# A change to a kernel

A Trainium2 kernel in raw Bass. Each change is traced through the code before it is run; then its result is given, and at the end why.

## The inputs

From the reference program:

~~~python
D_MODEL = 1024
BATCH = 1
SEQ = 256
DEPTH = 1
MEM_LEN = 256
SSM_WIDTH = 512
SSM_GROUP = 16
SSM_GROUPS = SSM_WIDTH // SSM_GROUP
SSM_STATE = 64
DSA_HEADS = 8
DSA_HEAD_DIM = 64
IDX_HEADS = 4
IDX_DIM = 64
IDX_TOPK_MAX = 256
Q_BLOCK = 128
MEM_HEADS = 4
MEM_HEAD_DIM = 128
N_BRANCHES = 3
ROPE_THETA = 10000.0
N_GROUPS = 4
EXPERTS_PER_GROUP = 8
N_EXPERTS = N_GROUPS * EXPERTS_PER_GROUP
TOP_K_EXPERTS = 2
EXPERT_FF = 512
EPS = 1e-6
IN_SPLITS = (SSM_WIDTH, DSA_HEADS * DSA_HEAD_DIM, DSA_HEAD_DIM, DSA_HEAD_DIM, IDX_HEADS * IDX_DIM, IDX_DIM, IDX_HEADS, MEM_HEADS * MEM_HEAD_DIM, N_BRANCHES * D_MODEL)
IN_COLS = sum(IN_SPLITS)
F32 = jnp.float32
DEPTH_2 = 2
SWA_HEADS = 8
SWA_KV_HEADS = 2
SWA_HEAD_DIM = 64
SWA_WINDOW = 128
SWA_BLOCK = 128
GLA_HEADS = 4
GLA_DK = D_MODEL // 2 // GLA_HEADS
GLA_DV = D_MODEL // GLA_HEADS
GLA_GATE_RANK = 16
GLA_TAU = 16.0
GLA_CHUNK = 64
D_FF = 2816
SWA_Q_W = SWA_HEADS * SWA_HEAD_DIM
SWA_KV_W = SWA_KV_HEADS * SWA_HEAD_DIM
def setup_inputs(seed=0):
    out = dict(first_inputs(seed))
    for name, value in second_inputs(seed + 1).items():
        if name != "x":
            out[name + "_2"] = value
    return out
def setup_inputs(seed=0):
    import zlib
    import numpy as np
    out = dict(_drawn_inputs(seed))
    spreads = {}
    factors = {'g_mem': 2.828,
     'lam_re': 8.0,
     'g_q': 3.005,
     'g_k': 4.494,
     'g_qm': 4.674,
     'g_km': 3.171,
     'b_group': 3.103,
     'b_expert': 3.42,
     'ffn1_norm_2': 4.233,
     'mix_norm_2': 3.057,
     'swa_q_norm_2': 8.0,
     'swa_k_norm_2': 8.0,
     'swa_sinks_2': 4.661,
     'gla_gate_bias_2': 2.988,
     'gla_out_norm_2': 6.419,
     'ffn2_norm_2': 5.13}
    for name, (base, spread) in spreads.items():
        noise = np.random.default_rng([zlib.crc32(name.encode()), seed]).standard_normal(out[name].shape)
        drawn = base * np.exp(spread * noise) if base else spread * noise
        out[name] = __import__('jax').numpy.asarray(drawn.astype(out[name].dtype))
    for name, factor in factors.items():
        out[name] = (out[name] * factor).astype(out[name].dtype)
    return out
~~~

## The kernel

This version passes the check below. Parts that the changes do not touch are left out, as marked.

~~~python
from contextlib import ExitStack
import numpy as np
import concourse.bass as bass
from concourse import mybir
F32 = mybir.dt.float32
F32R = mybir.dt.float32r
BF16 = mybir.dt.bfloat16
I32 = mybir.dt.int32
ALU = mybir.AluOpType
ACT = mybir.ActivationFunctionType
AX = mybir.AxisListType.X
P = 128
D = 1024
KB = D // P
SEQ = 256
NT = SEQ // P
# ... lines 17 to 22 left out
SSM_TILES = 16
EXPERTS = 32
GROUPS = 4
EXPERT_FF = 512
SLOTS = 32
SIDES = P // SLOTS
EXTRA_TILES = (2 * SEQ) // (SLOTS + 1)
TILES = EXPERTS + EXTRA_TILES
LAST = TILES - 1
LATE_AT = [3 * i + 4 for i in range(EXTRA_TILES - 1)] + [LAST - 1]
SLOTS_OF = [*range(LAST - 1), LAST, LAST - 1]
FIXED_AT = [q for q in range(TILES) if q not in LATE_AT]
GROUP_TILES = 4
PIECES = 2
TILE_GROUPS = -(-TILES // GROUP_TILES)
PAIRS = -(-TILES // 2)
RING = 9
LAYERS = 2
FF2 = 2816
CHUNK_FF = 512
FULL_CHUNKS = FF2 // CHUNK_FF
TAIL_FF = FF2 - FULL_CHUNKS * CHUNK_FF
GLA_CHUNK = 64
TOPK = SEQ // 4
RAW = 3
SPLIT = 4
PRE_RAW = 5
UNIT = 2048
# ... lines 51 to 57 stand in the diff
IN2 = dict(qa=(0, 512), kva=(512, 256), qb=(768, 512), kb=(1280, 512), vb=(1792, 1024),
           rb=(2816, 1024), glr=(3840, 16), ga=(3856, 1024), gb=(4880, 1024))
SIGNALS = ("meansq rstd rows gained turned_hi turned ssm_act ssm_vec ssm_params ssm_weights trig angle rope_angle "
           "rope_trig u_rows scanned rotated mixed gate_rows gelu_in gelu evacuated heads heads_turned values "
           "relued maxed exped probs probs_turned branch gates residual route_in route silu hidden "
           "hidden_turned masks places spots tables normed picked gathered gated "
           "expert_turned spread out_hi out_split scattered gate_ln decay decay_exp decayed gk_turned masked state columns").split()
class Order:
    def __init__(self):
        self.n, self.at, self.open, self.per = 0, {}, [], {}
    def event(self, name, by=1):
        assert name not in self.at, name
        self.at[name] = (self.n, tuple(x for x, _ in self.open))
        self.n += by
    def begin(self, loop):
        self.open.append((loop, self.n))
    def end(self, trips):
        loop, start = self.open.pop()
        self.per[loop] = self.n - start
        self.n = start + self.per[loop] * trips
    def number(self, name, regs):
        n, loops = self.at[name]
        for x in loops:
            n = regs[x] * self.per[x] + n
        return n
class Tally:
    def __init__(self):
        self.n, self.open = 0, []
    def next(self):
        self.n += 1
        return self.value()
# ... lines 89 to 95 left out
    def end(self, trips):
        _, per, start = self.open.pop()
# ... lines 98 to 110 left out
def plan():
    units, shape, tiles = Order(), {}, Order()
    marks = {s: Order() for s in SIGNALS}
    banks, fills, bank_of = [Order() for _ in range(8)], [], {}
# ... lines 115 to 117 left out
    def fill(name, b):
        banks[b].event(name)
        bank_of[name] = b
        fills.append(name)
    def begin(loop):
        units.begin(loop)
        tiles.begin(loop)
        for b in (*banks, *marks.values()):
            b.begin(loop)
    def end(trips):
        units.end(trips)
        tiles.end(trips)
        for b in (*banks, *marks.values()):
            b.end(trips)
    def mark(signal, *events):
        for e in events:
            marks[signal].event(e)
    def turn(tag, into, rows=False, gained=True, stats=True, split=True):
        parts = [(tag, hh, t) for hh in range(2) for t in range(2)]
        if rows:
            mark("rows", *parts)
        if gained and split:
            mark("gained", *parts)
        if split:
            mark("turned_hi", *parts)
        mark("turned", *parts)
        if stats:
            mark("rstd", tag)
        for b, (_, hh, t) in zip(into, parts):
            fill((tag + "T", hh, t), b)
    def panel(name, w=512, halves=2):
        for kh in range(halves):
            unit((name, kh), 4, w)
    turn("x", (0, 1, 2, 3), split=False)
# ... lines 152 to 159 stand in the diff
    mark("angle", 0, 1, 2, 3)
    mark("rope_angle", 0); mark("rope_trig", 0)
    mark("u_rows", 0, 1)
    mark("scanned", *range(SSM_TILES)); mark("rotated", *range(SSM_TILES)); mark("mixed", *range(SSM_TILES))
    mark("gelu_in", 0, 1); mark("gelu", 0, 1)
    mark("gate_rows", "hi")
    mark("meansq", "heads1"); mark("rstd", "heads1")
    mark("evacuated", *((n, t) for n in SCAN_PANELS for t in range(2)))
    mark("evacuated", ("glu", 0), ("glu", 1))
    mark("heads", "ik", "dq", "dk", "mq", "mk")
    for n in SCAN_PANELS:
        panel(n, IN1[n][1] if n in IN1 else 512)
    for h in range(2):
        fill(("y", h), 6 + h)
    for T in range(SSM_TILES):
        fill(("bu", T), T % 4)
    for n in SCAN_PANELS:
        for t in range(2):
            fill((n, t), 4 + t)
    for c in range(6):
        unit((("gate", c), 0), 4, 512)
        if c == 1:
            unit(("glu", 0), 4, 512)
        unit((("gate", c), 1), 4, 512)
        for t in range(2):
            fill(("gate", c, t), 4 + 2 * (c % 2) + t)
    small_bank = [0]
    def small(name):
# ... lines 188 to 243 left out
    for b, (hh, t) in enumerate((hh, t) for hh in range(2) for t in range(2)):
# ... lines 245 to 414 left out
def bass_hybrid_moe_then_swa_gla(nc, A, out):
    units, unit_shape, banks, bank_of, marks, tiles = plan()
    unit_names = list(units.at)
    PRE_UNITS = unit_names.index((("wo", 1), 1)) + 1
    with ExitStack() as ctx:
        def sbuf(name, shape, dt=F32):
            return ctx.enter_context(nc.sbuf_tensor(name, shape, dt))
        def semaphore(name):
# ... lines 423 to 446 left out
        xn = sbuf("xn", [P, NT, D])
# ... lines 448 to 450 left out
        at_W, W = placed("W", [P, W_SIZE])
# ... lines 452 to 493 left out
        o = 0
        o_q = o; q_sb = area(o, 2, 512); o += 1024
        o_kvi = o; kvi = area(o, 2, 452); o += 904
        o_qm = o; qm_sb = area(o, 2, 512); o += 1024
        o_km = o; km_sb = area(o, 2, 512); o += 1024
        vm_sb = area(o, 2, 512); o += 1024
        rope1 = area(o, 2, 2, 64); o += 256
        pos_row = area(o, SEQ); o += 256
        head_rows = area(o, SEQ + 384 + 32)
        t_row = area(o, SEQ); o += 256
        g_q1 = area(o, 64); g_k1 = area(o + 64, 64); g_qm1 = area(o + 128, P); g_km1 = area(o + 256, P); o += 384
        inv_freq = area(o, 32); o += 32
        base1 = o
        cos_t = area(o, SSM_TILES, SEQ); o_cos = o; o += 4096
        sin_t = area(o, SSM_TILES, SEQ); o_sin = o; o += 4096
        bb = area(o, 2, 4, P); o += 1024
        cc = area(o, 2, SSM_TILES, 32); o += 1024
        o_scan = o
        s_rot = area(o, 2, 2, SEQ); o += 1024
        o += 512
        par = area(o, 12, SSM_TILES); o += 192
        u_f = area(o, 4, SEQ); u_flat = area(o, 1024); o += 1024
        junk_mem = area(o_cos + 3072, 1024)
        rope_tmp = area(o, 2, 64); o += 128
        assert o <= W_SIZE, o
        pos_row_i = area(o_kvi, SEQ).bitcast(I32)
        bn = area(o_q, 2, SSM_TILES, 32)
        cc_minus = area(o_scan + 1024, SSM_TILES, 32)
        rrow1 = area(o_qm, SEQ)
# ... lines 523 to 529 stand in the diff
        kT = area(o + 11264, 4, SEQ)
        o_late = o + 12288
        branch_hi = [a_hi[:, 0:4], a_hi[:, 4:8], a_lo[:, 0:4]]
        key_bias = xn[:, 1, 0:2 * SEQ].rearrange("p (t s) -> p t s", s=SEQ)
        index_T = s_out.rearrange("p a b s -> p (a b) s")[:, 0:3]
        vpad = area(o_q + 512, 2, 2, P)
        o_P = o; probs = area(o, 8, SEQ); o += 2048
        relu = area(o_P, 4, 2, SEQ)
        o_pT = o; probsT = area(o, 2, 8, P); o += 2048
        isc = [area(o_pT, SEQ), area(o_late, SEQ)]
        allow = [area(o_pT + SEQ, SEQ), area(o_late + SEQ, SEQ)]
        top8 = inv_freq[:, 0:8]
        scrb1 = area(o_pT + 512, 1024)
        kdup = area(o_pT + 1536, 2, 2, P)
        scr1 = xn[:, 0, :]
        gated = area(o_P, 512)
        assert o <= W_SIZE, o
        o_tables = KB * SEQ
        o_gain = o_P + 512
        o_spread = o_gain + D
        o_hid = o_spread + 512
        o_free = o_hid + 512
        o_units = W_SIZE - 3 * UNIT
        assert o_free + 2 * UNIT <= o_units
        h_full = area(0, KB, SEQ)
        packed_rows = [area(KB * P * i, KB, GROUP_TILES, SLOTS) for i in range(2)]
        junk_f = area(o_spread, D)
        sil_e, hid_e = (area(o_hid + P * i, P) for i in range(2))
        hidT = [area(o_hid + P * i, SIDES, SLOTS) for i in (2, 3)]
# ... lines 559 to 582 left out
        before = area(o, P); o += P
# ... lines 584 to 637 left out
        probs2 = xn[:, :, :].rearrange("p a (h s) -> p (a h) s", s=SEQ)
        etmp = xn[:, 0, :].rearrange("p (a b) -> p a b", b=SEQ)
        kuT = xn[:, 1, :].rearrange("p (a b) -> p a b", b=SEQ)
# ... lines 641 to 647 left out
        bank_freed = [semaphore(f"bank_freed{b}") for b in range(8)]
# ... lines 649 to 667 left out
        mem_loaded = semaphore("mem_loaded")
# ... lines 669 to 678 left out
        vector_step = semaphore("vector_step")
# ... lines 680 to 729 left out
        def unit_source(name, regs):
# ... lines 731 to 757 left out
            if isinstance(n0, tuple):
                kind, c = n0
                if kind == "gate":
                    return rows(A["w_in"][0], n1, IN1["gate"][0] + 512 * c)
# ... lines 762 to 785 left out
        def _(sp):
# ... lines 787 to 805 left out
            gates_used = units.at[(("gate", 5), 1)][0] + 1
# ... lines 807 to 872 left out
        def _(pe):
# ... lines 874 to 880 left out
            def fill(ins, name):
                ins.then_inc(bank_filled[bank_of[name]], 1)
# ... lines 883 to 886 left out
            def released(m):
                if unsignalled:
                    unsignalled.pop()
# ... lines 890 to 962 left out
            def scan_piece(n, kh, t):
                lhs, name = m_full if n in ("km", "vm") else a_full, (n, kh)
                if kh == 0:
                    bank((n, t))
                if t == 0:
                    raw_unit(name)
                w, b, dst = unit_shape[name][1], E.pre_view(name), ps[:, bank_of[(n, t)], :]
                if n == "km":
                    pe.wait_ge(done["turned"], nth("turned", ("mem", kh, t)))
                for k in range(4):
                    m = product(dst[:, 0:w], lhs[:, 4 * kh + k, t * P:t * P + P], b[:, k, :], start=kh == k == 0,
                                stop=kh == 1 and k == 3)
                if t == 1:
                    unit_done()
                if kh == 1:
                    fill(m, (n, t))
# ... lines 979 to 1037 left out
            def turn_part(tag, hh, t, src):
                turn_blocks((tag + "T", hh, t), [src[:, t, (4 * hh + j) * P:(4 * hh + j + 1) * P] for j in range(4)])
            def turn_rows(tag, src=xn):
                for hh in range(2):
                    for t in range(2):
                        pe.wait_ge(done["rows"], nth("rows", (tag, hh, t)))
                        turn_part(tag, hh, t, src)
            def turn_half(tag, hh, signal, event, src=x_sb):
                for t in range(2):
                    pe.wait_ge(done[signal], nth(signal, (event, hh, t)))
                    turn_part(tag, hh, t, src)
            def turn_residual(tag, event):
                for hh in range(2):
                    for t in range(2):
                        pe.wait_ge(done["residual"], nth("residual", (event, hh, t)))
                        turn_part(tag, hh, t, x_sb)
            def roots_as_row(tag):
                dst = bank(("rrow", tag))
                pe.wait_ge(done["rstd"], nth("rstd", tag))
                for t in range(2):
                    m = pe.matmul(dst[:, t * P:t * P + P], r_of[tag][:, t:t + 1].broadcast_to([P, P]), ident,
                                  start=True, stop=True)
                fill(m, ("rrow", tag))
            pe.wait_ge(const_loaded, 16)
            pe.wait_ge(zeroed, 1)
            pe.wait_ge(x_loaded, 16)
            for hh in range(2):
                for t in range(2):
# ... lines 1066 to 1078 stand in the diff
            def read_out(pair):
                tiles_ = (2 * pair, 2 * pair + 1)
                pe.wait_ge(done["rotated"], nth("rotated", tiles_[1]))
                terms = ((cc[:, 1], 0, 0), (cc_minus, 0, 1), (cc[:, 0], 1, 0), (cc[:, 1], 1, 1))
                for i, (c_, trig, part) in enumerate(terms):
                    for T in tiles_:
                        r, j = 32 * (T % 4), T // 4
                        o_ = y_dst[j // 2][r:r + 32, (j % 2) * SEQ:(j % 2) * SEQ + SEQ]
                        m = pe.matmul(o_, c_[:, T, :], s_outs[T % 3][:, trig, part], start=i == 0, stop=i == 3,
                                      skip_group_check=True, tile_position=(0, r))
                        if i == 3:
                            m.then_inc(done["mixed"], 1)
            def drive(pair):
                tiles_ = (2 * pair, 2 * pair + 1)
                dst = [bank(("bu", T)) for T in tiles_]
                for i in range(2):
                    for T, d_ in zip(tiles_, dst):
                        r, j = 32 * (T % 4), T // 4
                        m = pe.matmul(d_[:, i * SEQ:i * SEQ + SEQ], bb[r:r + 32, i, j, :], u_f[r:r + 32, j, :],
# ... lines 1098 to 1104 stand in the diff
                if T % 2 == 0 and 2 <= T < SSM_TILES - 2:
                    drive(T // 2 + 1)
                scan_piece(*pieces.pop(0))
                if T % 2 == 1 and T >= 3:
                    read_out((T - 3) // 2)
                for _ in range(PIECES_WAITING.get(T, 0)):
                    scan_piece(*pieces.pop(0))
            assert not pieces
            def gate(c, between=None):
                rows_panel(halves(("gate", c)), [("gate", c, t) for t in range(2)], (g_hi, g_lo), between=between)
            def last_read_out():
                read_out(SSM_TILES // 2 - 1)
                for h in range(2):
                    close(("y", h), y_dst[h], 96, SEQ)
            def scores(tag, t, pairs, q_of, k_of):
                rows = half_rows if pairs == 4 else whole_rows
                rows([(tag, "S", t, p) for p in range(pairs)],
                     lambda j, p: q_of(2 * p + j, t), lambda j, p: k_of(2 * p + j))
            def turn_probs(tag, t, pairs, p_src):
                pe.wait_ge(done["probs"], nth("probs", (tag, t)))
                for p in range(pairs):
                    turn_blocks((tag, "PT", t, p), [p_src[:, 2 * p + j, s_ * P:s_ * P + P]
                                                    for j in range(2) for s_ in range(2)])
            def attended(tag, t, pairs, v_of, pT):
                dst = bank((tag, "O", t))
                for i in range(4):
                    heads = [i] if pairs == 2 else [2 * i, 2 * i + 1]
                    pe.wait_ge(done["probs_turned"], nth("probs_turned", (tag, t, heads[-1] // 2)))
# ... lines 1133 to 1165 left out
            gate(0, between=last_read_out)
# ... lines 1167 to 1169 left out
            gate(1, between=index_scores)
# ... lines 1171 to 1175 left out
            gate(2, between=first_scores)
            gate(3)
            turn_probs("dsa", 0, 4, probs)
            dsa_scores(1)
            gate(4)
# ... lines 1181 to 1185 left out
            gate(5)
# ... lines 1187 to 1222 left out
            for t in range(2):
                pe.wait_ge(done["residual"], nth("residual", ("wo", 1, t)))
                turn_part("f", 1, t, x_sb)
# ... lines 1226 to 1294 left out
            def gather(g, i):
                dst = bank(("G", g, i))
                for j in range(4):
                    kb = 4 * i + j
                    for t in range(2):
                        m = pe.matmul(dst[:, j * P:j * P + P], xn[:, t, kb * P:kb * P + P], pick[:, t, :],
                                      start=t == j == 0, stop=t == 1 and j == 3, skip_group_check=True)
                fill(m, ("G", g, i))
            def first_gather(i, t):
                dst = bank(("G", 0, i)) if t == 0 else ps[:, bank_of[("G", 0, i)], :]
                for j in range(4):
                    kb = 4 * i + j
                    m = pe.matmul(dst[:, j * P:j * P + P], xn[:, t, kb * P:kb * P + P], pick[:, t, :],
# ... lines 1308 to 1454 left out
            def residual_of_layer(event, hh, back):
                for t in range(2):
                    pe.wait_ge(done["residual"], nth("residual", (event, hh, t)) - back)
                    turn_part("n1", hh, t, x_sb)
# ... lines 1459 to 1462 left out
            for l in range(LAYERS):
# ... lines 1464 to 1583 left out
                for c in range(2):
                    rows_panel([("pa", c)], [("pa", c, t) for t in range(2)], (y_hi[:, 0], y_lo[:, 0]))
                    turn_half("o", c, "rows", "o", xn)
# ... lines 1587 to 1597 left out
        def _(act):
# ... lines 1599 to 1607 left out
            act.dma_start(xn[:, :, :], A["mem"].rearrange("a (t p) d -> p (a t) d", p=P)).then_inc(mem_loaded, 16)
# ... lines 1609 to 1621 left out
            def minus(name):
                n0 = units.at[name][0]
                hi_, lo_ = E.cast_halves(name)
                j = CAST_UNITS.index(name)
                act.wait_ge(cast_loaded[j % CAST_SLOTS], j // CAST_SLOTS * 16 + 16)
                act.wait_ge(unit_used, n0 + 1 - PRE_RAW)
                act.activation(lo_, hi_.bitcast(F32), ACT.Copy, scale=-1.0).then_inc(negated, 1)
# ... lines 1629 to 1686 left out
                act.wait_ge(scalar_step, step.next())
                act.activation(sin_t[:, s_], sin_t[:, s_], ACT.Sin, scale=6.283185).then_inc(done["trig"], 1)
                act.wait_ge(done["trig"], nth("trig", g))
            act.wait_ge(c_loaded, 16)
            act.activation(cc[:, 1], cc[:, 1], ACT.Copy, scale=-1.0).then_inc(scalar_step, 1)
            act.wait_ge(scalar_step, step.next())
            tables(0)
            act.wait_ge(mem_loaded, 16)
            stats("mem", xn, junk_mem)
            act.wait_ge(done["ssm_params"], nth("ssm_params", "b"))
            act.activation(cc_minus, cc[:, 0], ACT.Copy, scale=-1.0).then_inc(scalar_step, 1)
            act.wait_ge(scalar_step, step.next())
            for i in range(2):
                copy_out(("ssmT", i), i, bb[:, i].rearrange("p j s -> p (j s)"), signal="ssm_weights")
            for i, (n, dst, w) in enumerate((("km", km_sb, 512), ("vm", vm_sb, 512), ("kvi", kvi, 452), ("q", q_sb, 512),
                                             ("qm", qm_sb, 512))):
                if i == 0:
                    tables(1)
                for t in range(2):
                    copy_out((n, t), (n, t), dst[:, t, 0:w], lambda p_: p_[:, 0:w],
                             scale=r_of["mem" if n in ("km", "vm") else "x"][:, t:t + 1])
                if i in (1, 2):
                    tables(1 + i)
                if i == 1:
                    act.wait_ge(unit_used, E.unit_value(("vm", 1)) + 1)
                    act.wait_ge(done["turned"], nth("turned", ("x", 1, 1)))
                    act.activation(g_hi, a_full[:, :, :], ACT.Copy).then_inc(done["gate_rows"], 1)
                    act.wait_ge(done["gate_rows"], nth("gate_rows", "hi"))
# ... lines 1715 to 1724 stand in the diff
            r32 = lambda i: rope_tmp[:, i].rearrange("p (t d) -> p t d", d=32)
            act.activation(rope1[:, 0, :, 0:32], r32(1), ACT.Sin, scale=-1.0, bias=half_pi).then_inc(scalar_step, 1)
            act.wait_ge(scalar_step, step.next())
            act.activation(rope1[:, 0, :, 32:64], r32(1), ACT.Sin, scale=-1.0, bias=half_pi).then_inc(scalar_step, 1)
            act.wait_ge(scalar_step, step.next())
            act.activation(rope1[:, 1, :, 0:32], r32(0), ACT.Sin, scale=-1.0).then_inc(scalar_step, 1)
            act.wait_ge(scalar_step, step.next())
            act.activation(rope1[:, 1, :, 32:64], r32(0), ACT.Sin).then_inc(done["rope_trig"], 1)
            act.wait_ge(done["rope_trig"], nth("rope_trig", 0))
            def gate(c):
                for t in range(2):
# ... lines 1736 to 1742 stand in the diff
            for t in range(2):
                turned_out(("ikT", t), index_T[:, :, t * P:t * P + P], 3)
            gate(0)
            for h in range(2):
                act.wait_ge(done["gelu_in"], nth("gelu_in", h))
                act.activation(y_full[:, 1, 2 * h:2 * h + 2], y_g[:, 2 * h:2 * h + 2], ACT.Gelu_apprx_tanh)\
                    .then_inc(done["gelu"], 1)
                act.wait_ge(done["gelu"], nth("gelu", h))
            minus((("gate", 2), 0))
            for t in range(2):
                for p in range(2):
                    act.wait_ge(bank_filled[bank_of[("isc", t, p)]], fills(("isc", t, p)))
                    p_ = psum(("isc", t, p)).rearrange("p (j s) -> p j s", s=SEQ)
                    act.activation(relu[:, 2 * t + p], p_, ACT.Relu).then_inc(bank_freed[bank_of[("isc", t, p)]], 1)
                    act.wait_ge(bank_freed[bank_of[("isc", t, p)]], fills(("isc", t, p)))
                    act.sem_inc(done["relued"], 1)
            minus((("gate", 2), 1))
            for h in range(2):
                act.wait_ge(bank_filled[bank_of[("glu", h)]], fills(("glu", h)))
                p_ = psum(("glu", h)).rearrange("p (m s) -> p m s", s=SEQ)
                act.activation(u_f[:, 2 * h:2 * h + 2], p_, ACT.Sigmoid).then_inc(bank_freed[bank_of[("glu", h)]], 1)
                act.wait_ge(bank_freed[bank_of[("glu", h)]], fills(("glu", h)))
                act.sem_inc(done["evacuated"], 1)
            minus((("gate", 3), 0))
            for t in range(2):
                ts_ = slice(t * P, t * P + P)
                turned_out(("dqT", t), qT[:, :, ts_])
                turned_out(("dkT", t), kT[:, 0:1, ts_], 1)
            gate(1)
            minus((("gate", 3), 1))
            gate(2)
            minus((("gate", 4), 0))
# ... lines 1775 to 1793 left out
            minus((("gate", 4), 1))
            minus((("gate", 5), 0))
            gate(3)
            probs_out("dsa", 0, 4, probsT)
            minus((("gate", 5), 1))
            exponentials("dsa", 1, probs, 0, 8)
            gate(4)
# ... lines 1801 to 1807 left out
            act.wait_ge(unit_used, E.unit_value((("gate", 4), 1)) + 1)
# ... lines 1809 to 1814 left out
            gate(5)
# ... lines 1816 to 1953 left out
            for l in range(LAYERS):
# ... lines 1955 to 2080 left out
                for t in range(2):
                    for hp in range(2):
                        copy_out(("ob", t, hp), ("ob", t, hp), xn[:, t, hp * 512:hp * 512 + 512])
                for t in range(2):
                    for h in range(4):
                        ins = act.activation(glrT, xn[:, t, h * SEQ:h * SEQ + SEQ], ACT.Square,
# ... lines 2087 to 2119 left out
        def _(dve):
# ... lines 2121 to 2123 left out
            def lo(name, ahead=0):
                dve.wait_ge(hi_split, E.unit_value(name) + 1 + ahead)
                tt(E.lo_view(name, ahead), E.raw_view(name, ahead), E.hi_view(name, ahead).bitcast(F32), ALU.subtract)\
                    .then_inc(lo_split, 1)
            def lo1(name):
                hi, lo_ = E.pre_halves(name)
                dve.wait_ge(pre_hi, PRE_SPLIT.index(name) + 1)
                tt(lo_, E.pre_view(name), hi.bitcast(F32), ALU.subtract).then_inc(pre_lo, 1)
            def split_out(src, hi_, lo_):
                dve.tensor_copy(hi_, src).then_inc(vector_step, 1)
                dve.wait_ge(vector_step, step.next())
                return tt(lo_, src, hi_.bitcast(F32), ALU.subtract)
            def turned(tag, g=None, full=None, to=(a_hi, a_lo), parts=range(2), between=None, gains=True, rests=True):
                at = lambda hh, t: (slice(None), slice(4 * hh, 4 * hh + 4), slice(t * P, t * P + P))
                def rest(hh, t):
                    dve.wait_ge(done["turned_hi"], nth("turned_hi", (tag, hh, t)))
                    tt(to[1][at(hh, t)], full[at(hh, t)], to[0][at(hh, t)].bitcast(F32), ALU.subtract)\
                        .then_inc(done["turned"], 1)
                    dve.wait_ge(done["turned"], nth("turned", (tag, hh, t)))
                for hh in parts:
                    for t in range(2 if gains else 0):
# ... lines 2145 to 2152 left out
                        else:
                            dve.wait_ge(done["turned_hi"], nth("turned_hi", (tag, hh, t)))
                            tt(to[1][at(hh, t)], p_, to[0][at(hh, t)].bitcast(F32), ALU.subtract)\
# ... lines 2156 to 2187 left out
            tt(par[:, 6], par[:, 6], par[:, 7], ALU.subtract).then_inc(vector_step, 1)
# ... lines 2189 to 2191 left out
            tt(par[:, 8], par[:, 6], par[:, 7], ALU.subtract).then_inc(done["ssm_vec"], 1)
            dve.wait_ge(done["ssm_vec"], nth("ssm_vec", 0))
            def angle_parts():
# ... lines 2195 to 2205 left out
                tt(c_, c_, s_, ALU.subtract).then_inc(vector_step, 1)
# ... lines 2207 to 2213 left out
                tt(c_, c_, s_, ALU.subtract).then_inc(vector_step, 1)
                dve.wait_ge(vector_step, step.next())
            def angles(g):
                s_ = slice(4 * g, 4 * g + 4)
                c_, s__ = cos_t[:, s_], sin_t[:, s_]
                shape = [P, 4, 16, 16]
                tt(c_.rearrange("p t (a b) -> p t a b", b=16), angle_part[:, 0, s_].unsqueeze(2).broadcast_to(shape),
                   angle_part[:, 1, s_].unsqueeze(3).broadcast_to(shape), ALU.add).then_inc(vector_step, 1)
                dve.wait_ge(vector_step, step.next())
                ts(s__, c_, ROUND, -ROUND, ALU.add, ALU.add).then_inc(vector_step, 1)
                dve.wait_ge(vector_step, step.next())
                tt(s__, c_, s__, ALU.subtract).then_inc(done["angle"], 1)
                dve.wait_ge(done["angle"], nth("angle", g))
            angle_parts()
            angles(0)
# ... lines 2229 to 2255 left out
            tt(par[:, 5], par[:, 3], par[:, 5], ALU.subtract).then_inc(vector_step, 1)
            dve.wait_ge(vector_step, step.next())
            tt(par[:, 5], par[:, 5], par[:, 0], ALU.mult).then_inc(done["ssm_vec"], 1)
            dve.wait_ge(done["ssm_vec"], nth("ssm_vec", 1))
            dve.wait_ge(bank_filled[bank_of[("rrow", "x")]], fills(("rrow", "x")))
            dve.tensor_copy(rrow1, psum(("rrow", "x"))[:, 0:SEQ]).then_inc(bank_freed[bank_of[("rrow", "x")]], 1)
            dve.wait_ge(bank_freed[bank_of[("rrow", "x")]], fills(("rrow", "x")))
            for h in range(2):
                dve.wait_ge(bank_filled[bank_of[("uT", h)]], fills(("uT", h)))
                p_ = psum(("uT", h)).rearrange("p (m s) -> p m s", s=SEQ)
                tt(u_f[:, 2 * h:2 * h + 2], p_, rrow1.unsqueeze(1).broadcast_to([P, 2, SEQ]), ALU.mult)\
                    .then_inc(bank_freed[bank_of[("uT", h)]], 1)
                dve.wait_ge(bank_freed[bank_of[("uT", h)]], fills(("uT", h)))
                dve.sem_inc(done["u_rows"], 1)
            turned_full("mem", m_full)
            dve.wait_ge(pos_loaded, 32)
            dve.tensor_copy(pos_row, pos_row_i).then_inc(vector_step, 1)
            dve.wait_ge(vector_step, step.next())
            dve.tensor_copy(pos_col, posi[:, :]).then_inc(vector_step, 1)
            dve.wait_ge(vector_step, step.next())
            ra, rb_ = rope_tmp[:, 0], rope_tmp[:, 1]
            for t in range(2):
                ts(ra[:, 32 * t:32 * t + 32], inv_freq, pos_col[:, t:t + 1], None, ALU.mult).then_inc(vector_step, 1)
                dve.wait_ge(vector_step, step.next())
            ts(rb_, ra, 1.0 / TWO_PI, None, ALU.mult).then_inc(vector_step, 1)
            dve.wait_ge(vector_step, step.next())
            ts(rb_, rb_, ROUND, -ROUND, ALU.add, ALU.add).then_inc(vector_step, 1)
            dve.wait_ge(vector_step, step.next())
            stt(out=ra, in0=rb_, scalar=-6.28125, in1=ra, op0=ALU.mult, op1=ALU.add).then_inc(vector_step, 1)
            dve.wait_ge(vector_step, step.next())
            stt(out=ra, in0=rb_, scalar=-(TWO_PI - 6.28125), in1=ra, op0=ALU.mult, op1=ALU.add).then_inc(vector_step, 1)
# ... lines 2287 to 2296 stand in the diff
                v = psum(("bu", T)).rearrange("p (a s) -> p a s", s=SEQ)
# ... lines 2298 to 2309 stand in the diff
                dve.tensor_tensor_scan(s_rot[:, T % 2, 0], r_, sc_a[:, 0], 0.0, ALU.mult, ALU.add).then_inc(vector_step, 1)
                dve.wait_ge(vector_step, step.next())
                dve.tensor_tensor_scan(s_rot[:, T % 2, 1], r_, sc_a[:, 1], 0.0, ALU.mult, ALU.add).then_inc(done["scanned"], 1)
                dve.wait_ge(done["scanned"], nth("scanned", T))
            def rms_heads(src, n, d, at):
                tmp = scr[:, 0:n * d].rearrange("p (h d) -> p h d", d=d)
                if src.ndim == 4:
                    tmp4 = scr[:, 0:n * d].rearrange("p (a h d) -> p a h d", d=d, a=src.shape[1])
                    tt(tmp4, src, src, ALU.mult).then_inc(vector_step, 1)
                    dve.wait_ge(vector_step, step.next())
                else:
                    tt(tmp, src, src, ALU.mult).then_inc(vector_step, 1)
                    dve.wait_ge(vector_step, step.next())
                dve.tensor_reduce(hs[:, at:at + n], tmp, AX, ALU.add).then_inc(vector_step, 1)
                dve.wait_ge(vector_step, step.next())
            def scaled(src, n, d, at, g, last=None):
                ins = tt(src, src, hr[:, at:at + n].unsqueeze(2).broadcast_to([P, n, d]), ALU.mult)
                ins.then_inc(vector_step, 1)
                dve.wait_ge(vector_step, step.next())
                return tt(src, src, g.broadcast_to([P, n, d]), ALU.mult)
            def rope(x4, heads, table):
                n = 2 * heads * 64
                t1 = scr[:, 0:n].rearrange("p (t h d) -> p t h d", t=2, d=64)
                t2 = scrb[:, 0:n].rearrange("p (t h d) -> p t h d", t=2, d=64)
                tab = lambda i, a, b: table[:, i, :, a:b].unsqueeze(2).broadcast_to([P, 2, heads, b - a])
                tt(t1, x4, tab(0, 0, 64), ALU.mult).then_inc(vector_step, 1)
                dve.wait_ge(vector_step, step.next())
                tt(t2[:, :, :, 0:32], x4[:, :, :, 32:64], tab(1, 0, 32), ALU.mult).then_inc(vector_step, 1)
                dve.wait_ge(vector_step, step.next())
# ... lines 2339 to 2461 left out
            def scan_branch_rest():
                dve.wait_ge(branch_rounded, 2)
                tt(y_hi[:, 0], y_full[:, 0], branch_hi[0].bitcast(F32), ALU.subtract).then_inc(done["branch"], 1)
                dve.wait_ge(done["branch"], nth("branch", "ssm_rest"))
            def attended(tag, t, slot, rounded):
# ... lines 2467 to 2469 left out
                tt(y_hi[at], p_, branch_hi[slot][:, :, t * P:t * P + P].bitcast(F32), ALU.subtract)\
# ... lines 2471 to 2473 left out
            def weighted_up(i, c):
                br = ("ssm", "dsa", "mem")[i]
                dve.wait_ge(done["gates"], nth("gates", br))
                for t in range(2):
                    dve.wait_ge(bank_filled[bank_of[("up", br, c, t)]], fills(("up", br, c, t)))
                    p_ = psum(("up", br, c, t))
                    dst, g_ = xn[:, t, c * 512:c * 512 + 512], gates1[:, t, 2 * i + c, :]
# ... lines 2481 to 2582 left out
            def gained_rows(c, t):
                part = slice(512 * c, 512 * c + 512)
                ins = tt(xn[:, t, part].rearrange("p (k s) -> p k s", k=4), by_part(x_sb[:, t, part]),
# ... lines 2586 to 2645 left out
            def route():
# ... lines 2647 to 2690 left out
                tt(rts(0, 4), G, bc(rts(1, 1), 4), ALU.subtract).then_inc(done["route_in"], 1)
                dve.wait_ge(done["route_in"], nth("route_in", 0))
                tt(rts(5, 1), rts(5, 1), rts(4, 1), ALU.subtract).then_inc(done["route_in"], 1)
# ... lines 2694 to 2712 left out
            def places():
# ... lines 2714 to 2726 left out
                stt(out=shift, in0=earlier, scalar=3.0, in1=late_from, op0=ALU.mult, op1=ALU.subtract)\
# ... lines 2728 to 2744 left out
            def later_groups():
                tt(p_group, p_place.rearrange("p t j -> p (t j)").unsqueeze(2).broadcast_to([P, 4, TILE_GROUPS]),
                   group_at.unsqueeze(1).broadcast_to([P, 4, TILE_GROUPS]), ALU.subtract).then_inc(vector_step, 1)
# ... lines 2748 to 2850 left out
            def output_rest(q, c):
# ... lines 2852 to 2855 left out
                ins = tt(out_parts[q // 2 % 2][(others, *part)], psum(("ey", q))[rows, 0:SEQ],
                         out_parts[q // 2 % 2][(rows, *part)].bitcast(F32), ALU.subtract)
# ... lines 2858 to 2932 left out
            for l in range(LAYERS):
# ... lines 2934 to 2953 left out
                scr, scrb = scr2, xn[:, 1, :]
# ... lines 2955 to 3014 left out
                def row_maxima(t):
# ... lines 3016 to 3027 left out
                    tt(snk, sinks[:, l, :], mx, ALU.subtract).then_inc(vector_step, 1)
# ... lines 3029 to 3061 left out
                stt(out=flat(gb_), in0=flat(gb_), scalar=0.0, in1=flat(etmp), op0=ALU.min, op1=ALU.subtract).then_inc(vector_step, 1)
# ... lines 3063 to 3070 left out
                tt(chunks(gb_), chunks(etmp), ref(GLA_CHUNK - 1), ALU.subtract).then_inc(done["decay"], 1)
# ... lines 3072 to 3081 left out
                tt(chunks(gb_), chunks(etmp), ref(GLA_CHUNK // 2 - 1), ALU.subtract).then_inc(done["decay"], 1)
# ... lines 3083 to 3087 left out
                tt(chunks(gb_), chunks(etmp), ref(GLA_CHUNK // 2 - 1), ALU.subtract).then_inc(done["decay"], 1)
# ... lines 3089 to 3124 left out
                for hh in range(2):
                    for t in range(2):
                        dve.wait_ge(done["evacuated"], nth("evacuated", ("rb", hh, t)))
                        for h in (2 * hh, 2 * hh + 1):
                            o_h = xn[:, t, h * SEQ:h * SEQ + SEQ]
# ... lines 3130 to 3183 left out
        def _(pool):
            E = Engine(counts_steps=True)
            nth, step = E.nth, E.step
            pool.memset(zero_b[:, :], 0.0).then_inc(zeroed, 1)
            pool.wait_ge(done["ssm_vec"], nth("ssm_vec", 1))
            pool.wait_ge(b_loaded, 16)
            f_re, f_im = (par[:, i].unsqueeze(2).broadcast_to([P, SSM_TILES, 32]) for i in (4, 5))
            b_t = area(o_scan + 1024, SSM_TILES, 32)
            pool.tensor_tensor(bsc[:, 0], bn[:, 0], f_re, ALU.mult).then_inc(pool_step, 1)
            pool.wait_ge(pool_step, step.next())
            pool.tensor_tensor(b_t, bn[:, 1], f_im, ALU.mult).then_inc(pool_step, 1)
            pool.wait_ge(pool_step, step.next())
            pool.tensor_tensor(bsc[:, 0], bsc[:, 0], b_t, ALU.subtract).then_inc(pool_step, 1)
            pool.wait_ge(pool_step, step.next())
            pool.tensor_tensor(bsc[:, 1], bn[:, 1], f_re, ALU.mult).then_inc(pool_step, 1)
            pool.wait_ge(pool_step, step.next())
            pool.tensor_tensor(b_t, bn[:, 0], f_im, ALU.mult).then_inc(pool_step, 1)
            pool.wait_ge(pool_step, step.next())
            pool.tensor_tensor(bsc[:, 1], bsc[:, 1], b_t, ALU.add).then_inc(done["ssm_params"], 1)
            pool.wait_ge(done["ssm_params"], nth("ssm_params", "b"))
            def cast_load(j):
                name, slot = CAST_UNITS[j], j % CAST_SLOTS
                if j >= CAST_SLOTS:
                    pool.wait_ge(unit_used, units.at[CAST_UNITS[j - CAST_SLOTS]][0] + 1)
                pool.dma_start(E.cast_halves(name)[0], unit_source(name, {})).then_inc(cast_loaded[slot], 16)
            def add_raw(j):
                name = CAST_UNITS[j]
                pool.wait_ge(negated, j + 1)
                pool.dma_start(E.cast_halves(name)[1], unit_source(name, {}), accum_op=ALU.add)\
                    .then_inc(rest_loaded[E.pre_slot(name)], 16)
# ... lines 3214 to 3225 stand in the diff
                if T >= 3:
                    pool.wait_ge(done["mixed"], nth("mixed", T - 3))
                pool.tensor_tensor(s_outs[T % 3][:, 0], s_, sinb, ALU.mult).then_inc(pool_step, 1)
                pool.wait_ge(pool_step, step.next())
                pool.tensor_tensor(s_outs[T % 3][:, 1], s_, cosb, ALU.mult).then_inc(done["rotated"], 1)
# ... lines 3231 to 3239 stand in the diff
                    cast_load(j + 2)
                add_raw(j)
            pool.wait_ge(done["residual"], nth("residual", ("moe", 1, 1)))
            pool.dma_start(rope2, A["rope2"].rearrange("(t p) (a d) -> p t a d", p=P, d=64)).then_inc(block2_loaded, 16)
            pool.dma_start(swa_bias, A["swa_bias"].rearrange("(t p) s -> p t s", p=P)).then_inc(block2_loaded, 16)
            pool.dma_start(reset, A["reset"].partition_broadcast(P)).then_inc(block2_loaded, 16)
            pool.dma_start(gla_mask, A["gla_mask"]).then_inc(block2_loaded, 16)
_PACKED = ("g_mem", "g_mix", "g_ffn", "ffn1_norm_2", "mix_norm_2", "ffn2_norm_2", "gla_out_norm_2", "swa_q_norm_2",
           "swa_k_norm_2", "swa_sinks_2", "gla_gate_bias_2", "d_skip", "w_group", "w_expert", "b_group", "b_expert",
           "g_q", "g_k", "g_qm", "g_km", "log_dt", "lam_re", "lam_im", "b_re", "b_im", "c_re", "c_im")
def shape_constants():
    pos = np.arange(SEQ, dtype=np.float32)
    ang = (pos[:, None] * _inv_freq()[None, :]).astype(np.float32)
    cos, sin = np.cos(ang), np.sin(ang)
    q, k = np.arange(SEQ)[:, None], np.arange(SEQ)[None, :]
    s, t = np.arange(P)[:, None], np.arange(P)[None, :]
    return {
        "rope2": np.concatenate([cos, cos, -sin, sin], axis=1).astype(np.float32),
        "swa_bias": np.where((k <= q) & (k > q - 128), 0.0, NEG).astype(np.float32),
        "reset": (np.arange(SEQ) % GLA_CHUNK != 0).astype(np.float32),
        "gla_mask": ((s <= t) & (s // GLA_CHUNK == t // GLA_CHUNK)).astype(np.float32),
    }
def _inv_freq():
    return (1.0 / (10000.0 ** (np.arange(0, 64, 2, dtype=np.float32) / 64))).astype(np.float32)
def packed_inputs(a):
    def columns(v):
        return v.reshape(-1, P).T
    def rows(v):
# ... lines 3268 to 3309 left out
~~~

## The check

Each version is built for the chip and then run in the instruction-level simulator with its race detector on. The run must end, and the outputs must be finite and agree with the reference within bounds. A version can fail by a data race, a semaphore race, a deadlock, NaN or inf, wrong values, a read of memory that it has not written, or a refusal by the build. The simulator fills memory that was never written with NaN and refuses most reads of bytes that still belong to an earlier tile.

## Change 1, to the kernel above

~~~diff
--- before.py
+++ after.py
@@ -51,7 +51,7 @@
 IN1 = dict(u=(0, 512), q=(512, 512), kvi=(1024, 452), qm=(1476, 512), gate=(1988, 3072))
 SCAN_PANELS = ("km", "vm", "kvi", "q", "qm")
 SCAN_PIECES = [(n, kh, t) for n in SCAN_PANELS for kh in range(2) for t in range(2)]
-PIECES_WAITING = {1: 2, 5: 1, 9: 1}
+PIECES_WAITING = {1: 2}
 PRE_SPLIT = [("up", br, c) for br in ("ssm", "dsa", "mem") for c in range(2)] + [(("wo", c), kh) for c in range(2) for kh in range(2)]
 CAST_UNITS = [(("gate", c), kh) for c in range(6) for kh in range(2)]
 CAST_SLOTS = 5
@@ -152,8 +152,8 @@
     panel("u")
     fill(("uT", 0), 4); fill(("uT", 1), 5)
     fill(("rrow", "x"), 0)
-    fill(("ssmT", 0), 1); fill(("ssmT", 1), 2)
     turn("mem", (3, 0, 1, 2), split=False)
+    fill(("ssmT", 0), 6); fill(("ssmT", 1), 7)
     mark("ssm_act", 0, 1); mark("ssm_vec", 0, 1); mark("ssm_params", "b")
     mark("ssm_weights", 0, 1)
     mark("trig", 0, 1, 2, 3)
@@ -523,7 +523,6 @@
         bsc = area(o_scan, 2, SSM_TILES, 32)
         y_g = area(o_scan, 4, SEQ)
         sc_a = xn[:, 0, 0:512].rearrange("p (a b) -> p a b", b=SEQ)
-        sc_b = xn[:, 0, 512:1024].rearrange("p (a b) -> p a b", b=SEQ)
         o = base1
         gates1 = area(o + 4096, NT, 6, 512)
         qT = area(o + 10240, 4, SEQ)
@@ -1066,13 +1065,16 @@
                     turn_part("x", hh, t, x_sb)
             raw_columns(halves("u"), [("uT", 0), ("uT", 1)], fresh="x")
             roots_as_row("x")
+            pe.wait_ge(mem_loaded, 16)
+            for hh in range(2):
+                for t in range(2):
+                    turn_part("mem", hh, t, xn)
+            pieces = list(SCAN_PIECES)
+            scan_piece(*pieces.pop(0))
             pe.wait_ge(done["ssm_params"], nth("ssm_params", "b"))
             for i in range(2):
                 turn_blocks(("ssmT", i), [bsc[:, i, 4 * j:4 * j + 4, :].rearrange("p a b -> p (a b)") for j in range(4)])
-            pe.wait_ge(mem_loaded, 16)
-            for hh in range(2):
-                for t in range(2):
-                    turn_part("mem", hh, t, xn)
+            scan_piece(*pieces.pop(0))
             pe.wait_ge(done["ssm_weights"], nth("ssm_weights", 1))
             pe.wait_ge(done["u_rows"], nth("u_rows", 1))
             y_dst = [bank(("y", h)) for h in range(2)]
@@ -1098,7 +1100,6 @@
                                       start=True, stop=True, tile_position=(r, 0))
                         if i == 1:
                             fill(m, ("bu", T))
-            pieces = list(SCAN_PIECES)
             drive(0)
             drive(1)
             for T in range(SSM_TILES):
@@ -1715,10 +1716,10 @@
                     act.activation(g_lo[:, :, :], g_hi.bitcast(F32), ACT.Copy, scale=-1.0).then_inc(gate_rows_negated, 1)
                 if i == 2:
                     minus((("gate", 0), 0))
+                    minus((("gate", 0), 1))
                 if i == 3:
-                    minus((("gate", 0), 1))
-                if i == 4:
                     minus((("gate", 1), 0))
+                    minus((("gate", 1), 1))
             act.wait_ge(done["rope_angle"], nth("rope_angle", 0))
             act.activation(rope_tmp[:, 1], rope_tmp[:, 0], ACT.Abs).then_inc(scalar_step, 1)
             act.wait_ge(scalar_step, step.next())
@@ -1736,7 +1737,6 @@
                     copy_out(("gate", c, t), None, gates1[:, t, c, :], scale=r_of["x"][:, t:t + 1])
             def turned_out(name, dst, n=4):
                 copy_out(name, name, dst, lambda p_: p_[:, 0:n * P].rearrange("p (j s) -> p j s", s=P), signal="heads_turned")
-            minus((("gate", 1), 1))
             act.wait_ge(done["meansq"], nth("meansq", "heads1"))
             act.activation(hr[:, 0:34], hs[:, 0:34], ACT.Sqrt, scale=1.0 / 64, bias=eps).then_inc(done["rstd"], 1)
             act.wait_ge(done["rstd"], nth("rstd", "heads1"))
@@ -2287,10 +2287,11 @@
             dve.wait_ge(vector_step, step.next())
             ts(ra, ra, 3.1415925, -3.1415925, ALU.min, ALU.max).then_inc(done["rope_angle"], 1)
             dve.wait_ge(done["rope_angle"], nth("rope_angle", 0))
+            angles(1)
+            angles(2)
+            angles(3)
             dve.wait_ge(done["rstd"], nth("rstd", "mem"))
             for T in range(SSM_TILES):
-                if T % 4 == 1 and T < 12:
-                    angles(1 + T // 4)
                 if T % 4 == 0:
                     dve.wait_ge(done["trig"], nth("trig", T // 4))
                 dve.wait_ge(bank_filled[bank_of[("bu", T)]], fills(("bu", T)))
@@ -2298,12 +2299,12 @@
                 cosb, sinb = (x_[:, T:T + 1, :].broadcast_to([P, 2, SEQ]) for x_ in (cos_t, sin_t))
                 tt(sc_a, v, cosb, ALU.mult).then_inc(vector_step, 1)
                 dve.wait_ge(vector_step, step.next())
-                tt(sc_b, v, sinb, ALU.mult).then_inc(bank_freed[bank_of[("bu", T)]], 1)
+                tt(v, v, sinb, ALU.mult).then_inc(vector_step, 1)
+                dve.wait_ge(vector_step, step.next())
+                tt(sc_a[:, 0], sc_a[:, 0], v[:, 1], ALU.add).then_inc(vector_step, 1)
+                dve.wait_ge(vector_step, step.next())
+                tt(sc_a[:, 1], sc_a[:, 1], v[:, 0], ALU.subtract).then_inc(bank_freed[bank_of[("bu", T)]], 1)
                 dve.wait_ge(bank_freed[bank_of[("bu", T)]], fills(("bu", T)))
-                tt(sc_a[:, 0], sc_a[:, 0], sc_b[:, 1], ALU.add).then_inc(vector_step, 1)
-                dve.wait_ge(vector_step, step.next())
-                tt(sc_a[:, 1], sc_a[:, 1], sc_b[:, 0], ALU.subtract).then_inc(vector_step, 1)
-                dve.wait_ge(vector_step, step.next())
                 if T >= 2:
                     dve.wait_ge(done["rotated"], nth("rotated", T - 2))
                 r_ = par[:, 9, T:T + 1].broadcast_to([P, SEQ])
@@ -3214,12 +3215,12 @@
             for j in range(CAST_SLOTS - 1):
                 cast_load(j)
             for T in range(SSM_TILES):
-                if T == 9:
+                if T == 7:
                     pool.wait_ge(gate_rows_negated, 1)
                     pool.dma_start(g_lo[:, :, :].rearrange("p k s -> p (k s)"), a_full[:, :, :].rearrange("p k s -> p (k s)"), accum_op=ALU.add)\
                         .then_inc(gate_rows_rest, 16)
-                if T in (13, 14):
-                    add_raw(T - 13)
+                if T in (9, 11, 13, 15):
+                    add_raw((T - 9) // 2)
                 pool.wait_ge(done["scanned"], nth("scanned", T))
                 s_ = s_rot[:, T % 2]
                 cosb, sinb = (x_[:, T:T + 1, :].broadcast_to([P, 2, SEQ]) for x_ in (cos_t, sin_t))
@@ -3231,9 +3232,7 @@
                 pool.wait_ge(done["rotated"], nth("rotated", T))
             pool.wait_ge(gate_rows_rest, 16)
             pool.wait_ge(unit_used, E.unit_value(("qm", 1)) + 1)
-            add_raw(2)
             cast_load(CAST_SLOTS - 1)
-            add_raw(3)
             cast_load(CAST_SLOTS)
             for j in range(4, len(CAST_UNITS)):
                 if j + 2 < len(CAST_UNITS):
~~~

### Trace

1. Hunks in order.
- `PIECES_WAITING` becomes `{1: 2}`.
- In the plan, `ssmT` moves from banks 1, 2 to banks 6, 7, after the `mem` turn.
- `sc_b` (xn[:, 0, 512:1024]) is dropped.
- PE: the `mem` turn and one scan piece now precede the `ssmT` turns, and a second piece follows them. `pieces` is created earlier.
- ACT: `minus` for gate (0,1), (1,0), (1,1) moves earlier (i = 2, 3, 3).
- DVE: `angles(1..3)` move ahead of the wait on `rstd` "mem".
- DVE: the rotation's second product is written into PSUM `v`, and `bank_freed` moves to the last subtract.
- Pool: the g_lo add moves to T == 7, and `add_raw` 0..3 to T = 9, 11, 13, 15.

2. Piece count. `SCAN_PIECES` holds 5·2·2 = 20. Two are popped before the loop, 16 inside it (one per T) and 2 extra at T = 1, so 20. The old total was 16 + 2 + 1 + 1 = 20. `assert not pieces` holds.

3. Bank order.
- Bank 0 gets xT, rrow, memT and then bu. PE issues rrow before the mem turn, matching the plan.
- Banks 1 and 2 get xT, memT, bu.
- Banks 6 and 7 get ssmT and then y. PE issues the `ssmT` turns before `y_dst = [bank(("y", h)) ...]`.
- Banks 4 and 5 get uT and then km; the early pieces (km, 0, 0) and (km, 0, 1) wait there for uT, which DVE frees in the `u_rows` loop.
The orders agree.

4. Does the early piece before `ssmT` deadlock? It waits on `turned` ("mem", 0, 0), which comes from DVE's `turned_full("mem", m_full)`. DVE reaches that after rrow and uT, both issued earlier by PE. ACT's wait for `ssm_params` depends on Pool and on `ssm_vec` 1, which DVE signals before rrow. ACT's later copy of `ssmT` waits for PE, and PE's two pieces need no later ACT work. No cycle appears in the printed lines.

5. `minus` waits on `unit_used >= n0 + 1 - PRE_RAW` with PRE_RAW = 5. Units by number: u 0-1, km 2-3, vm 4-5, kvi 6-7, q 8-9, qm 10-11, gate00 12, gate01 13, gate10 14, glu 15, gate11 16.
- gate01 waits for 9 (q0 used). At i = 2, kvi is already evacuated, so banks 4 and 5 are free for q0.
- gate10 waits for 10 (q1 used) and gate11 for 12 (qm1 used). At i = 3 q is evacuated, so the qm pieces can run.
The order of `negated` is still 0, 1, 2, 3, matching `CAST_UNITS`.

6. Pool's `add_raw(j)` waits on `negated >= j + 1`. For T ≥ 1, T + 5 pieces are done after trip T.
- T = 9 needs kvi (piece 12, at PE trip 7).
- T = 11 needs q0 (piece 14, trip 9).
- T = 13 needs q1 (piece 16, trip 11).
- T = 15 needs qm1 (piece 20, trip 15), issued before `read_out(6)` of that trip.
PE's gates before piece 20 include `read_out(5)` at trip 13 (rotated 11) and drive(7), which needs bu 10 and 11 freed. Pool blocked before tile 15 has already rotated tile 14. No cycle. The T == 7 g_lo add needs vm1 used (piece 8, trip 3), which is earlier still.

7. The rotation. `tt(v, v, sinb, ...)` has one PSUM input, one SBUF input and an fp32 output into PSUM. The Trainium skill's PSUM page allows VectorE 4-byte writes and at most one PSUM tensor input. The add reads `v[:, 1]` and the subtract reads `v[:, 0]`, each with one PSUM input. Each step has a `vector_step` wait, and the last increments `bank_freed` and waits on it before the scans. The signs match the old ones. PE refills the bank only after that release, with `start=True`. This closes, and `sc_b` has no printed reader left.

8. The moved `angles(1..3)`. `angles(3)` writes `c_ = cos_t[:, 12:16]`, words o_cos + 12·256 = o_cos + 3072 to o_cos + 4095. The kernel also has `junk_mem = area(o_cos + 3072, 1024)`: the same 1024 words. ACT runs `stats("mem", xn, junk_mem)` after `act.wait_ge(mem_loaded, 16)`. Does anything put that before DVE's write?

9. Before the change, `angles(3)` ran at T = 9, behind `dve.wait_ge(done["rstd"], nth("rstd", "mem"))`, whose increment ends those statistics. It now runs before that wait. `angles` is printed whole and contains only waits on its own `vector_step` and `angle`.

10. Is there an indirect order through what DVE did earlier? In the old plan memT in banks 1 and 2 followed `ssmT`, whose banks ACT frees in `copy_out(("ssmT", i), ...)` after `stats("mem")`. So `turned_full("mem")` on DVE was itself behind the statistics. Now memT in banks 1 and 2 follows xT directly, and PE waits only for `mem_loaded` and earlier releases. The pos, rope and `rope_angle` lines wait on `pos_loaded` or DVE's own semaphores. `ssm_weights`, which ACT signals after the statistics, gates only PE's later `drive`, which DVE meets at bu, after `angles(3)`.

11. The bodies of `stats` and `turned_full` are left out. The argument name and the `rstd` wait indicate that `stats` writes its squares into `junk_mem`. The mem scale enters ACT's copies via `r_of["mem"]`, so no printed reason makes `turned_full` wait for `rstd`. Engines run independently, as the Trainium skill's architecture overview states, and order between them comes only from semaphores. ACT's writes of `junk_mem` and DVE's writes of `cos_t[:, 12:16]` are therefore unordered. If ACT's write lands between DVE's write of `cos_t[:, 12:16]` and its reads of it, the angles of tiles 12..15 are also corrupted.

12. `angles(1)` and `angles(2)` write tiles 4..11, o_cos + 1024 to + 3071, clear of `junk_mem`; the tables on ACT wait on `angle`. sin_t starts at o_cos + 4096, also clear.

13. Piece counts, banks, negations and the PSUM product all close. The fault is the write-write overlap of `junk_mem` and `cos_t[:, 12:16]`, exposed because the old orderings (the `rstd` wait and the ssmT bank release among them) were lost together. The forecast is a data race reported between ACT and DVE; the remaining doubt lies in the unprinted `stats` and `turned_full`.

Verdict before the run: it fails with a data race (chance of passing: 9 in 100).

### Result

The version failed with a data race.

~~~text
RaceCondition: Single-core race (core 0)
WRITE(W) without proper synchronization with prior op WRITE(W) which is Activation instruction #23, but this WRITE is only synchronized with Activation instructions through #17.
Prior Instruction I-12543 : ACT Activation wait:S[scalar_step]>=10 out=[dt.float32@W_set+9256:[[19304, 128], [1, 1024]], dt.float32@C_set+869:[[1064, 128], [1, 1]]] in=[dt.float32@xn_set+1024:[[2048, 128], [1, 1024]], 0, 1, 0] func=ActivationFunctionType.Square  update:S[scalar_step]++1
Current Instruction I-15264 : DVE TensorTensor wait:S[angle]>=3 out=[dt.float32@W_set+9256:[[19304, 128], [1, 1024]]] in=[dt.float32@y_full_52_set+192:[[3072, 128], [16, 4], [0, 16], [1, 16]], dt.float32@y_full_52_set+448:[[3072, 128], [1, 64], [0, 16]]] op=AluOpType.add  update:S[vector_step]++1
~~~

## Trying a fix

Steps 8 to 11 found it. Activation #23, the Square into W_set+9256, is `stats` filling `junk_mem`; the DVE add waiting for angle >= 3 is `angles(3)` writing `cos_t[:, 12:16]` there. It is synchronized only through #17 and must follow `rstd` "mem".

~~~diff
--- before.py
+++ after.py
@@ -2290,6 +2290,6 @@
             angles(1)
             angles(2)
+            dve.wait_ge(done["rstd"], nth("rstd", "mem"))
             angles(3)
-            dve.wait_ge(done["rstd"], nth("rstd", "mem"))
             for T in range(SSM_TILES):
                 if T % 4 == 0:
~~~

The wait on `rstd` "mem" puts the statistics before the write of tiles 12 to 15; `angles(1)` and `angles(2)` stay clear of `junk_mem`. Event numbers and `vector_step` counts keep their order. ACT reaches that `rstd` needing only angle 0, so no cycle arises. What remains is a later fault hidden so far, in the earlier g_lo add, the earlier raw adds or left-out lines on slot reuse. Chance of passing: 85 in 100.

The patched version deadlocked.

~~~text
DeadlockException: Deadlock detected!
simulate(): machine quiescent with 16 timeline(s) still parked — deadlock:
  Core 0: ACT waits for PE, PE waits for ACT.
  Core 0: ACT is stuck at I-12629 (Activation, kernel.py:1629): unit_used (Sem1
~~~

### A second try, on top of the first

The race is gone; a deadlock that it hid now shows. The message, cut after "Sem1", puts ACT at the activation in `minus`, waiting on `unit_used`. Gate (1,1) is unit 16 and needs 16 + 1 - 5 = 12, so qm1. `unit_done()` takes no instruction, and `unsignalled` suggests, likely, that the next unit's product carries the increment. After qm1 that product belongs to `gate(0)`, whose banks 4 and 5 wait for ACT to copy out `qm` at i = 4, behind this `minus` at i = 3. Gates (0,0), (0,1) and (1,0) need 8, 9 and 10, carried by products that ACT has already freed. So this `minus` must follow the `qm` copies. The fourth `add_raw` waits for this same `minus`: at T == 15 it holds back `rotated` 15, which `last_read_out` in `gate(0)` awaits. Both return to their old places.

~~~diff
--- before.py
+++ after.py
@@ -1720,5 +1720,4 @@
                 if i == 3:
                     minus((("gate", 1), 0))
-                    minus((("gate", 1), 1))
             act.wait_ge(done["rope_angle"], nth("rope_angle", 0))
             act.activation(rope_tmp[:, 1], rope_tmp[:, 0], ACT.Abs).then_inc(scalar_step, 1)
@@ -1738,4 +1737,5 @@
             def turned_out(name, dst, n=4):
                 copy_out(name, name, dst, lambda p_: p_[:, 0:n * P].rearrange("p (j s) -> p j s", s=P), signal="heads_turned")
+            minus((("gate", 1), 1))
             act.wait_ge(done["meansq"], nth("meansq", "heads1"))
             act.activation(hr[:, 0:34], hs[:, 0:34], ACT.Sqrt, scale=1.0 / 64, bias=eps).then_inc(done["rstd"], 1)
@@ -3220,5 +3220,5 @@
                     pool.dma_start(g_lo[:, :, :].rearrange("p k s -> p (k s)"), a_full[:, :, :].rearrange("p k s -> p (k s)"), accum_op=ALU.add)\
                         .then_inc(gate_rows_rest, 16)
-                if T in (9, 11, 13, 15):
+                if T in (9, 11, 13):
                     add_raw((T - 9) // 2)
                 pool.wait_ge(done["scanned"], nth("scanned", T))
@@ -3234,4 +3234,5 @@
             pool.wait_ge(unit_used, E.unit_value(("qm", 1)) + 1)
             cast_load(CAST_SLOTS - 1)
+            add_raw(3)
             cast_load(CAST_SLOTS)
             for j in range(4, len(CAST_UNITS)):
~~~

ACT copies out `qm` before it waits for count 12, so PE can enter `gate(0)`, and Pool rotates tile 15 without that wait. `negated` still rises in the order of `CAST_UNITS`, and each `add_raw` occurs once. The three earlier additions need `unit_used` counts 8, 9 and 10, signalled by trips 8, 10 and 12 even with one piece of delay. The remaining risk is the left-out signalling code or a further hidden race. Chance of passing: 84 in 100.

The patched version passed the check.

The pass confirms the three moves together; it was not run on a chip. They cure the race and the deadlock, but no run tested the move of `add_raw(3)` alone, so its need is not proven. How `unit_done()` signals was a guess at left-out lines, and the cut message does not show which `minus` ACT was stuck in, so gate (1,1) is inferred from the printed waits. Given up are the early `minus` of gate (1,1), its raw addition before tile 15, and `angles(3)` ahead of the `rstd` wait.

## Why change 1 failed

Two engines' writes to the same bytes need a semaphore path between them; the Trainium skill's architecture overview has engines run in parallel and meet only through semaphores. Before the change, the `rstd` "mem" wait and the release of the `ssmT` banks by ACT, after its statistics, gave that path. The fault is real on a chip too: a square that lands between DVE's write and its reads would overwrite the angles of tiles 12 to 15. How often this happens was not run.

The deadlock has its own rule: an engine may not wait for a count whose increment sits behind work that the engine itself has yet to free. Before the change, the `minus` of gate (1,1) stood after the whole copy loop, so the `qm` banks were already released when ACT waited. The printed lines make the qm1 pieces runnable after the `q` copies; that their increment comes only with a later product rests on left-out code. The runs bear out that reading without proving it.

The trace in hindsight. The forecast of a data race was right. Step 8 decided it by matching `cos_t[:, 12:16]` with `junk_mem`; steps 9 and 10, which showed that both orderings were lost, hold.

Step 11 rested on the left-out bodies of `stats` and `turned_full`. The message settles the first, and the second in effect, since DVE was synchronized only through ACT instruction 17.

The trace named no second fault. Step 5 took the qm pieces' ability to run as enough for the `minus` of gate (1,1), and step 6 built the T = 15 addition on it. Step 13 repeats the slip where it says that the negations close. After the race was cured, ACT and PE deadlocked with ACT at a `minus`. The patched version moves both back and passes; which of the two moves it needed was not separated. It keeps the product written into PSUM (step 7).

To carry over. When work is moved ahead of a wait, compare every word it writes with scratch areas that alias it and find which semaphore ordered them; also check whether a bank reassignment in the same change removes an indirect order. When a wait is moved earlier, find the instruction that carries its last increment, not only the work it counts, and check that nothing before that instruction needs work that the waiting engine does only after the wait.
